# A change to a kernel

A Trainium2 kernel in raw Bass. Each change is traced through the code before it is run; then its result is given, and at the end why.

## The inputs

From the reference program:

~~~python
D_MODEL = 1024
BATCH = 1
SEQ = 256
DEPTH = 2
GRID_W = 64
CTX_LEN = 256
HEAD_DIM = 64
ATT_Q_HEADS = 8
ATT_KV_HEADS = 2
ATT_WINDOW = 128
ATT_BLOCK = 128
RET_HEADS = 4
RET_CHUNK = 128
RET_K_SCALE = HEAD_DIM ** -0.5
CONV_CH = 256
CONV_WIDTH = 31
ROPE_BASE = 10000.0
ROPE_FREQS = HEAD_DIM // 4
D_ATT = ATT_Q_HEADS * HEAD_DIM
D_RET = RET_HEADS * HEAD_DIM
D_MIX = D_ATT + D_RET + CONV_CH
ATT_KV_W = ATT_KV_HEADS * HEAD_DIM
C_ATT_K = 0
C_ATT_V = C_ATT_K + ATT_KV_W
C_RET_K = C_ATT_V + ATT_KV_W
C_RET_V = C_RET_K + D_RET
KV_COLS = C_RET_V + D_RET
C_ATT_Q = KV_COLS
C_RET_Q = C_ATT_Q + D_ATT
C_RET_G = C_RET_Q + D_RET
C_CONV = C_RET_G + D_RET
IN_COLS = C_CONV + 2 * CONV_CH
D_FF = 2816
N_EXPERTS = 8
TOP_K = 2
D_FF_EXPERT = 3584
N_DENSE = (DEPTH + 1) // 2
N_MOE = DEPTH // 2
EPS = 1e-6
NEG_INF = -1e30
kernel_name = 'hybrid_parallel_heads_dit_block'
~~~

The reference program's inputs, by name, type and shape:

~~~text
x: float32 [1, 256, 1024]
c: float32 [1, 1024]
ctx: float32 [1, 256, 1024]
c_ctx: float32 [1024]
ada_w: float32 [2, 1024, 6144]
ada_b: float32 [2, 6144]
norm1_w: float32 [2, 1024]
norm2_w: float32 [2, 1024]
w_in: float32 [2, 1024, 2304]
w_out: float32 [2, 1024, 1024]
q_norm_w: float32 [2, 64]
k_norm_w: float32 [2, 64]
attn_sink: float32 [2, 8]
ret_decay_f: float32 [2, 4]
ret_decay_b: float32 [2, 4]
ret_gn_w: float32 [2, 256]
conv_w: float32 [2, 31, 256]
conv_b: float32 [2, 256]
conv_ln_w: float32 [2, 256]
conv_ln_b: float32 [2, 256]
ffn_w_gate: float32 [1, 1024, 2816]
ffn_w_up: float32 [1, 1024, 2816]
ffn_w_down: float32 [1, 2816, 1024]
router_w: float32 [1, 1024, 8]
moe_w_gate: float32 [1, 8, 1024, 3584]
moe_w_up: float32 [1, 8, 1024, 3584]
moe_w_down: float32 [1, 8, 3584, 1024]
~~~

## The kernel

This version passes the check below. Parts that the changes do not touch are left out, as marked.

~~~python
from contextlib import ExitStack
import concourse.bass as bass
from concourse import mybir
ALU = mybir.AluOpType
ACT = mybir.ActivationFunctionType
AX = mybir.AxisListType
F32 = mybir.dt.float32
F32R = mybir.dt.float32r
I32 = mybir.dt.int32
P = 128
D_MODEL, SEQ, CTX_LEN, DEPTH = 1024, 256, 256, 2
HEAD_DIM, Q_HEADS, KV_HEADS, RET_HEADS = 64, 8, 2, 4
# ... lines 13 to 18 left out
NT = 2 * TT
C_K, C_V, C_RK, C_RV, C_Q, C_RQ, C_RG, C_CONV, IN_COLS = 0, 128, 256, 512, 768, 1280, 1536, 1792, 2304
# ... lines 21 to 53 left out
    part = np.arange(P)
# ... lines 55 to 97 left out
def build(nc, io, place):
    ctx = ExitStack()
    with ctx:
# ... lines 101 to 110 left out
        _, YS_t = phase(("gap_ys", TT * D_MODEL, F32), ("YS", 2 * D_MODEL, F32R))
# ... lines 112 to 156 left out
        bank = [ctx.enter_context(nc.psum_tensor(f"bank{i}", [P, 512], F32)) for i in range(8)]
        VB, AB, OB = bank[0:4], bank[4:7], bank[7]
        rows_bank = (OB, VB[3], VB[3])
# ... lines 160 to 162 left out
        ident = table("identity")
# ... lines 164 to 166 left out
        KB = 256
        raw_t, parts_t = phase(("raw", 32 * KB, F32), ("parts", 64 * KB, F32R))
        row_t = [None] * 3
        for group, row_kb in ((0, 92), (1, 27), (2, 27)):
            _, row_t[group] = phase((f"gap_row{group}", row_kb * KB, F32), (f"row{group}", SLICE, F32))
        _, RT_t = phase(("gap_RT", 76 * KB, F32), ("RT", 8 * KB, F32))
        _, more0_t, _, more1_t = phase(("gap_more0", 104 * KB, F32), ("more0", 8 * KB, F32), ("gap_more1", 8 * KB, F32), ("more1", 8 * KB, F32))
        _, PT_t = phase(("gap_PT", 64 * KB, F32), ("PT", 8 * KB, F32))
        _, CA0_t = phase(("gap_CA0", 92 * KB, F32), ("CA0", 2 * KB, F32))
        _, distance_t = phase(("gap_distance", 80 * KB, F32), ("distance", 4 * KB, F32))
        CBW = SEQ + CONV_WIDTH - 1
        (_, AD_t, CB_t, AKT, _, decay_t, SC_t, gb, _, VW_t, hTr_t, proj_t, QK_t, RO_t, ST_t, mask_t) = phase(
# ... lines 179 to 182 left out
        _, heads_t, _, hTf_t, _, xn_t = phase(
            ("gap_heads", 96 * KB, F32), ("heads", 8 * KB, F32), ("gap_hTf", 24 * KB, F32), ("hTf", 16 * KB, F32),
            ("gap_xn", 12 * KB, F32), ("xn", 16 * KB, F32))
        _, SG_t, YG_t, _, HFr_t, HF_t = phase(
            ("gap_sg", 88 * KB, F32), ("SG", 4 * KB, F32), ("YG", 4 * KB, F32), ("gap_hfr", 32 * KB, F32),
            ("HFr", 44 * KB, F32R), ("HF", 4 * KB, F32))
        _, XEr_t, HTr_t, SA_t, ACC_t, PA_t, XF_t, HE_t, SCAT_t, _, SGE_t, GBX = phase(
# ... lines 190 to 192 left out
        _, xnx_t = phase(("gap_xnx", 24 * KB, F32), ("xnx", 8 * KB, F32))
        _, hx0_t, _, hx1_t = phase(("gap_hx0", 88 * KB, F32), ("hx0", 4 * KB, F32), ("gap_hx1", 80 * KB, F32), ("hx1", 4 * KB, F32))
        _, hxc_t = phase(("gap_hxc", 72 * KB, F32), ("hxc", 8 * KB, F32))
# ... lines 196 to 209 left out
        PT = PT_t[:, :].rearrange("p (b k) -> p b k", b=4)
# ... lines 211 to 224 left out
        RT = RT_t[:, :].rearrange("p (b t n) -> p b t n", b=4, t=NT)
# ... lines 226 to 247 left out
        YS = YS_t[:, :].rearrange("p (two n) -> p two n", two=2)
# ... lines 249 to 255 left out
        rows_out, cols_full, vectors_full = sem("modulation_rows_ready"), sem("modulation_columns_full"), sem("vectors_full")
# ... lines 257 to 303 left out
        v_step, a_step, p_step = sem("vector_step"), sem("scalar_step"), sem("gpsimd_step")
# ... lines 305 to 331 left out
        def cols(w, a, b, k0=0, k1=KT):
            return w[k0 * P:k1 * P, a:b].rearrange("(k p) n -> p k n", p=P)
        IN_SLICES = [(C_Q, C_RQ), (0, 384), (384, 768), (C_RQ, C_CONV), (C_CONV, IN_COLS)]
        HALVES = ((0, KT // 2), (KT // 2, KT))
# ... lines 336 to 340 left out
        ADA_FIRST = [0, 2 * EARLY, 2 * EARLY + 2 * ADA_SLICES, 4 * ADA_SLICES]
# ... lines 342 to 344 left out
        def ada_item(layer, s, half, r):
            w = io["ada_w"][layer][:, s * SLICE:(s + 1) * SLICE].rearrange("(p k) n -> p k n", k=KT)
            k0, k1 = HALVES[half]
            order_in.append((True, len(adas)))
            adas.append((w[:, k0:k1, :], s, half, r))
# ... lines 350 to 358 left out
        for layer in range(DEPTH):
# ... lines 360 to 363 left out
            for a, b in IN_SLICES:
                for k0, k1 in HALVES:
                    split_item([cols(io["w_in"][layer], a, b, k0, k1)], k1 - k0, b - a, n % 2, (n + layer) % 2)
# ... lines 367 to 369 left out
            for h in range(2):
                for k0, k1 in HALVES:
                    split_item([cols(io["w_out"][layer], h * SLICE, (h + 1) * SLICE, k0, k1)],
                               k1 - k0, SLICE, n % 2, (n + layer) % 2)
# ... lines 374 to 413 left out
        def _(pe):
# ... lines 415 to 417 left out
            def open_v(name=None):
                n = n_v[0]
                n_v[0] += 1
                turn_v[0] = (turn_v[0] + 1) % ring_v[0]
                b = VB[turn_v[0]]
                if turn_v[0] in user_v:
                    pe.wait_ge(v_done, user_v[turn_v[0]] + 1)
                user_v[turn_v[0]] = n
                v_bank.append(b)
                if name:
                    job[name] = n
                return b
            def next_a(name, free, count):
                n = n_a[0]
                n_a[0] += 1
                i = n % len(AB)
                if i in user_a:
                    pe.wait_ge(*user_a[i])
                user_a[i] = (free, count)
                a_bank.append(AB[i])
                if name:
                    full[name] = n
                return AB[i]
            def open_a(name=None):
                d_a[0] += 1
                if name:
                    job[name] = d_a[0] - 1
                return next_a(name, a_done, d_a[0])
            def open_mix(layer, t, half):
                mixed[layer, t, half] = len(mixed) + 1
                return next_a(("mix", layer, t, half), mix_lo, len(mixed))
            def next_item():
                n = n_i[0]
                n_i[0] += 1
                _, k, width, _, s = items[n]
                pe.wait_ge(lo_ready, n + 1)
                hi, lo = (parts[:, s, i, 0:k * width].rearrange("p (k n) -> p k n", k=k) for i in range(2))
                return n, hi, lo
            def part_used(n, mm):
                n_u[0] += 1
                mm.then_inc(slot_used, 1)
                last_use[n] = (slot_used, n_u[0])
            def three(out, st, mv, start, stop):
# ... lines 461 to 466 stand in the diff
                n_h[0] += 1
                group = 0 if n < ADA_FIRST[1] else 1 if n < ADA_FIRST[2] else 2
                opening, closing = n == ADA_FIRST[group], n + 1 == ADA_FIRST[group + 1]
                _, s, half, r = adas[n]
                pe.wait_ge(raw_loaded[r], 16 * ada_loaded[n])
                w = ada_slot(r)
                b = rows_bank[group]
                c0 = COND_PAD - 2 * s
                for j in range(KT // 2):
                    mm = nc.tensor.matmul(b[32 * j:32 * j + 32, :], cond[:, half * KT // 2 + j, c0:c0 + 32], w[:, j, :],
                                          start=opening, stop=closing)
                mm.then_inc(ada_used, 1)
            def fold_rows(group):
                c0, c1 = ((0, 2 * EARLY), (0, ADA_COLS), (2 * EARLY, ADA_COLS))[group]
                fold = table("fold")[:, c0:c1]
                bias = table("bias_mixed" if group == 1 else "bias_same")[0:2 * ADA_SLICES, c0:c1]
                for j in range(SLICE // P):
                    out = OB[:, ADA_COLS * j + c0:ADA_COLS * j + c1]
                    nc.tensor.matmul(out, row[group][:, j * P:(j + 1) * P], fold, start=True, stop=False)
                    mm = nc.tensor.matmul(out, biasr[:, j * P:(j + 1) * P], bias, start=False, stop=True)
                mm.then_inc(cols_full, 1)
            def turn_vectors():
                after(small_in, 16 * N_COLUMNS)
                nc.tensor.transpose(OB[:, 96:96 + 2 * KT + 2], vrows[:, :], ident[0:2 * KT + 2, 0:2 * KT + 2])\
                    .then_inc(vectors_full, 1)
            def turn_normalized(streams, first_chunk=0, last_chunk=KT):
                if first_chunk == 0:
                    after(xn_ready, TT * len(streams))
                for kp, s in [(kp, s) for kp in range(KT // 2) for s in streams][first_chunk:last_chunk]:
                    b = open_v(("normalized", n_norm[0], kp, s)) if s == 0 else open_a(("normalized", n_norm[0], kp, s))
                    for kk in range(2):
                        for t in range(TT):
                            k = 2 * kp + kk
                            mm = nc.tensor.transpose(b[:, (kk * TT + t) * P:(kk * TT + t + 1) * P],
                                                     xn[:, s * TT + t, k * P:(k + 1) * P], ident)
                    mm.then_inc(v_full if s == 0 else a_full, 1)
                if last_chunk >= len(streams) * KT // 2:
                    n_norm[0] += 1
            def turn_stream(s):
                after(xn_ready, TT)
                for kp in range(KT // 2):
                    name = ("stream", s, kp)
                    b = open_v(name) if s else open_a(name)
                    for kk in range(2):
                        for t in range(TT):
                            k = 2 * kp + kk
                            src = xn[:, TT + t, k * P:(k + 1) * P] if s else xnx[:, t, k * P:(k + 1) * P]
                            mm = nc.tensor.transpose(b[:, (kk * TT + t) * P:(kk * TT + t + 1) * P], src, ident)
                    mm.then_inc(v_full if s else a_full, 1)
            def project_in(layer):
                for a, b_ in IN_SLICES[:-1]:
                    if a == C_RQ:
# ... lines 519 to 524 stand in the diff
                            if a == C_Q and t % TT == 0:
                                after(h_lo, KT // 4)
                            if layer and t == TT and a == 0 and k0 == 0:
                                after(h_lo, KT // 2)
                            if layer and t == 1 and a == C_Q and k0:
                                turn_stream(1)
                            tok = slice(t * P, (t + 1) * P)
                            for k in range(k0, k1):
                                mm = three(outs[t][:, 0:b_ - a], (hTr[:, 0, k, tok], hTr[:, 1, k, tok]),
                                           (hi[:, k - k0, :], lo[:, k - k0, :]), k == 0, k == KT - 1)
                            if k1 == KT:
                                mm.then_inc(v_full if t % 2 == 0 else a_full, 1)
                        if k0 == 0:
                            part_used(n, mm)
                    last_use[n] = (a_full, n_a[0])
            def conv_slice(layer):
                cols_ = (SEQ + CTX_LEN) if layer == 0 else SEQ
                bank_ = VB[3]
                loaded, done = {}, 0
                for ct in range(2):
                    for half in (1, 0):
                        if done:
                            pe.wait_ge(conv_gone, CONV_OUTS * layer + done)
                        else:
                            pe.wait_ge(v_done, user_v[3] + 1)
                        done += 1
                        c0 = half * CONV_CH + ct * P
                        for k in range(KT):
                            if k // 4 not in loaded:
                                loaded[k // 4] = next_item()
                            n, hi, lo = loaded[k // 4]
                            mm = three(bank_[:, 0:cols_], (hi[:, k % 4, c0:c0 + P], lo[:, k % 4, c0:c0 + P]),
# ... lines 557 to 564 left out
            def turn_heads(layer):
                b = open_v(("taps", layer))
                for ct in range(2):
                    mm = nc.tensor.transpose(b[:, ct * 32:ct * 32 + CONV_WIDTH],
                                             convwr[:, ct * P:(ct + 1) * P], ident[0:CONV_WIDTH, 0:CONV_WIDTH])
# ... lines 570 to 572 left out
                for t in tiles_of(layer):
                    b = open_v()
                    for i, c in enumerate((C_RQ, C_RQ + P, C_RK, C_RK + P)):
                        mm = nc.tensor.transpose(b[:, i * P:(i + 1) * P], proj[:, t, c:c + P], ident)
                    mm.then_inc(v_full, 1)
            def turn_qk(layer):
                bk = OB
                for t in range(NT):
# ... lines 581 to 583 left out
                    if t in tiles_of(layer):
                        for r in range(4):
                            mm = nc.tensor.transpose(b[:, r * P:(r + 1) * P],
                                                     QK[:, t, 2 * r:2 * r + 2, :].rearrange("p h d -> p (h d)"), ident)
                        mm.then_inc(a_full, 1)
                    mm = nc.tensor.transpose(bk[:, t * P:(t + 1) * P],
                                             QK[:, t, 8:10, :].rearrange("p h d -> p (h d)"), ident)
                    mm.then_inc(att_done, 1)
            def states():
                b = open_v()
# ... lines 594 to 601 left out
            def retention(layer, conv):
                pieces = 1 if layer == 0 else 2
                def scores(s, h):
                    b = open_v(("decayed", layer, s, h))
# ... lines 606 to 612 left out
                def apply(s, h, outs):
                    pe.wait_ge(v_done, job[("decayed", layer, s, h)] + 1)
                    for it in range(TT):
                        for jt in range(TT):
                            mm = nc.tensor.matmul(outs[it][:, h * 64:(h + 1) * 64],
# ... lines 618 to 623 left out
                for s in ((0, 1) if layer == 0 else (0,)):
                    for _ in range(pieces):
# ... lines 626 to 628 left out
                    outs = [open_a(("inner", layer, s)), open_a()]
                    for h in range(RET_HEADS):
# ... lines 631 to 633 left out
                        for _ in range(pieces):
                            next(conv)
                        apply(s, h, outs)
                assert next(conv, None) is None
                turn_qk(layer)
                for t in range(TT):
                    b = open_v()
# ... lines 641 to 644 left out
            def turn_attended(layer, t):
                b = open_mix(layer, t, 0)
                for i in range(4):
                    c = C_Q + i * P
                    mm = nc.tensor.transpose(b[:, i * P:(i + 1) * P], proj[:, t, c:c + P], ident)
                mm.then_inc(a_full, 1)
            def attention(layer):
# ... lines 652 to 655 left out
                def scores(n):
                    t, r, g = its[n]
                    b = open_v()
                    k0 = 0 if t < TT else SEQ
                    nc.tensor.matmul(b[:, k0:2 * SEQ], AQT[64 * g:64 * g + 64, r, t, :], AKT[64 * g:64 * g + 64, k0:],
                                     start=True, stop=True).then_inc(v_full, 1)
                def turn(n):
# ... lines 663 to 665 left out
                    for kb in range(0 if t < TT else TT, NT):
                        mm = nc.tensor.transpose(b[:, kb * P:(kb + 1) * P], SC[:, n % 4, kb * P:(kb + 1) * P], ident)
                    mm.then_inc(a_full, 1)
                def values(n):
# ... lines 670 to 675 left out
                    for kb in range(first, NT):
                        mm = nc.tensor.matmul(OB[:, head * 64:(head + 1) * 64], PT[:, n % 4, kb * P:(kb + 1) * P],
# ... lines 678 to 681 left out
                for m in range(last + 2):
# ... lines 683 to 693 left out
                    if m < last:
                        for _ in range(ADA_ITEMS[layer][m]):
                            ada_product()
                    if m in range(CONV_TURN[layer], CONV_TURN[layer] + len(tiles_of(layer)) // 2):
                        turn_conv(layer, m - CONV_TURN[layer])
            def turn_conv(layer, pair):
                pe.wait_ge(tap_done, CONV_WIDTH * (layer + 1))
                pe.wait_ge(pool_tap, (CONV_WIDTH - 1) * (layer + 1))
                b = open_v()
                for i in range(TT):
                    for ct in range(2):
                        mm = nc.tensor.transpose(b[:, (2 * i + ct) * P:(2 * i + ct + 1) * P], CA[ct][:, pair, i * P:(i + 1) * P], ident)
                mm.then_inc(v_full, 1)
            def turn_rest(layer):
                after(act_mix)
                for t in order_of(layer):
                    b = open_mix(layer, t, 1)
                    for i in range(4):
                        c = C_RQ + i * P
                        mm = nc.tensor.transpose(b[:, i * P:(i + 1) * P], proj[:, t, c:c + P], ident)
                    mm.then_inc(a_full, 1)
            def spread_gate(group, streams):
                for s in streams:
                    for half in range(2):
                        b = open_a()
                        for i in range(4):
                            c = group * KT + half * 4 + i
                            mm = nc.tensor.matmul(b[:, i * P:(i + 1) * P], ada[:, c, s:s + 1].broadcast_to([P, P]), ident,
                                                  start=True, stop=True)
                        mm.then_inc(a_full, 1)
            def project_out(layer):
                tiles = order_of(layer)
                after(rows_out)
                ring_v[0] = len(VB)
                for half in range(2):
                    outs = {}
# ... lines 730 to 739 stand in the diff
                                           (hi[:, k - k0, :], lo[:, k - k0, :]), k == 0, k == KT - 1)
                            if k1 == KT:
                                mm.then_inc(v_full, 1)
                            if k0 == 0 and i == len(tiles) - 1:
                                part_used(n, mm)
                            if half == 0 and k0 == 0:
                                if i == 0:
                                    after(att_read)
                                    turn_attended(layer, tiles[-1])
                                if i == len(tiles) // 2 - 1:
                                    turn_rest(layer)
                                    fold_rows(layer + 1)
                            if half == 0 and k0 and i == 0:
                                after(mod2_ready)
                                spread_gate(2, (0, 1) if layer == 0 else (0,))
                                job[("gates", layer)] = d_a[0] - 1
                    last_use[n] = (v_full, n_v[0])
                    if layer:
                        spread_gate(5, (0,))
                        project_last()
                        break
                job[("mixed", layer)] = n_v[0]
            def routed_banks(t):
                return open_v(("turned_low", t)), open_a(("turned_high", t))
            def turn_routed(t, banks):
                after(xn_ready)
                signals = [down_half, down_done] * CREDIT if t else []
                for k in range(KT):
                    mm = nc.tensor.transpose(banks[k // 4][:, (k % 4) * P:(k % 4 + 1) * P], xn[:, t, k * P:(k + 1) * P], ident)
                    if k % 4 == 3:
                        mm.then_inc(a_full if k // 4 else v_full, 1)
                    elif signals:
                        mm.then_inc(signals.pop(), 1)
            def project_last():
                held = []
                for t in range(TT):
                    banks = routed_banks(0) if t else None
                    out = open_v()
                    tok = slice(t * P, (t + 1) * P)
                    for k in range(KT):
                        if t == 0 and k % 4 == 0:
                            held.append(next_item())
                        if t and k == 6:
                            turn_routed(0, banks)
                        n, hi, lo = held[k // 4]
                        mm = three(out[:, :], (hTr[:, 0, k, tok], hTr[:, 1, k, tok]), (hi[:, k % 4, :], lo[:, k % 4, :]),
                                   k == 0, k == KT - 1)
                        if t and k == 3:
                            part_used(n, mm)
                    mm.then_inc(v_full, 1)
                last_use[n] = (v_full, n_v[0])
            def open_second(s):
                return [(open_a if kp % 2 else open_v)(("second", s, kp)) for kp in range(KT // 2)]
            def turn_second(s, banks):
                after(xn_ready, TT)
                for kp, b in enumerate(banks):
                    for kk in range(2):
                        for t in range(TT):
                            k = 2 * kp + kk
                            mm = nc.tensor.transpose(b[:, (kk * TT + t) * P:(kk * TT + t + 1) * P],
                                                     xn[:, s * TT + t, k * P:(k + 1) * P], ident)
                    mm.then_inc(a_full if kp % 2 else v_full, 1)
            def first_hidden():
                turn_second(1, open_second(1))
# ... lines 804 to 809 stand in the diff
                        for k in range(KT):
                            if half == 0 and k % (KT // 2) == 0:
                                after(h_lo, KT // 4)
                            mm = three(b[:, c], (hi[:, k, half * P:(half + 1) * P], lo[:, k, half * P:(half + 1) * P]),
                                       (hTr[:, 0, k, c], hTr[:, 1, k, c]), k == 0, k == KT - 1)
                        if s == 0:
                            mm.then_inc(v_full if half else a_full, 1)
                        elif half == 0:
                            turn_second(0, x_banks)
                last_use[n] = (v_full, n_v[0])
            def down_order(f0, f1, tiles):
                if f1 == HALF_FF:
                    return [(f, t) for t in tiles for f in range(f0, f1)]
                return [(f, t) for f in range(f0, f1) for t in tiles]
            def dense_ffn():
                first_hidden()
                for p0 in range(0, FF_TILES, HALF_FF):
                    for f in range(max(p0, 1), p0 + HALF_FF):
                        n, hi, lo = next_item()
                        for half in range(2):
                            b = open_a(("gate", f)) if half == 0 else open_v(("up", f))
                            c0 = half * P
                            for k in range(KT):
                                mm = three(b[:, :], (hi[:, k, c0:c0 + P], lo[:, k, c0:c0 + P]),
                                           (hTr[:, 0, k, :], hTr[:, 1, k, :]), k == 0, k == KT - 1)
                            mm.then_inc(a_full if half == 0 else v_full, 1)
                        last_use[n] = (v_full, n_v[0])
                    if p0 == 0:
                        spread_gate(5, (0, 1))
                        gate_rows_out = d_a[0]
                    if p0:
                        turn_vectors()
                    for half in range(2 if p0 == 0 else 1):
                        outs = [open_v() for _ in range(NT)]
                        for f0, f1 in ff_split:
# ... lines 845 to 849 left out
                            for f, t in down_order(f0, f1, range(NT)):
                                tok = slice(t * P, (t + 1) * P)
                                mm = three(outs[t][:, :], (HFr[:, 0, f, tok], HFr[:, 1, f, tok]),
                                           (hi[:, f - f0, :], lo[:, f - f0, :]), f == 0, f == HALF_FF - 1)
                                if f == HALF_FF - 1:
                                    mm.then_inc(v_full, 1)
                            if f1 < HALF_FF:
                                part_used(n, mm)
                            else:
                                last_use[n] = (v_full, n_v[0])
                held = []
                for s in range(2):
                    outs = [open_v() for _ in range(TT)]
                    for j, (f0, f1) in enumerate(ff_split):
                        if s == 0:
                            held.append(next_item())
                        n, hi, lo = held[j]
                        if s and f1 == HALF_FF:
                            turn_stream(0)
                        for f, t in down_order(f0, f1, range(TT)):
                            tok = slice((s * TT + t) * P, (s * TT + t + 1) * P)
                            mm = three(outs[t][:, :], (HFr[:, 0, f, tok], HFr[:, 1, f, tok]),
                                       (hi[:, f - f0, :], lo[:, f - f0, :]), f == 0, f == HALF_FF - 1)
                            if f == HALF_FF - 1:
                                mm.then_inc(v_full, 1)
                        if s and f1 < HALF_FF:
                            part_used(n, mm)
                    last_use[n] = (v_full, n_v[0])
            def routing():
                banks = routed_banks(1)
                b = open_v()
# ... lines 881 to 887 stand in the diff
                        mm = nc.tensor.matmul(b[:, t * N_EXPERTS:(t + 1) * N_EXPERTS], hTf[:, k, t * P:(t + 1) * P],
                                              routw[:, k, :],
                                              start=(k == 0), stop=(k == KT - 1))
# ... lines 891 to 896 stand in the diff
                nc.tensor.matmul(b[:, 8:16], table("ones"), chosen[:, 0, :], start=True, stop=False)
                nc.tensor.matmul(b[:, 8:16], table("before"), chosen[:, 1, :], start=False, stop=True)
                nc.tensor.matmul(b[:, 16:24], table("ones"), chosen[:, 0, :], start=True, stop=False)
                nc.tensor.matmul(b[:, 16:24], table("ones"), chosen[:, 1, :], start=False, stop=True).then_inc(v_full, 1)
            def experts(part):
                G, U, Y, T, M = bank[0], bank[1], bank[2:4], bank[4:6], bank[6:8]
                s0 = part * N_EXPERTS * EF_SLICES
                e0, j0 = part * N_EXPERTS, part * N_EXPERTS
                def gather(i, j):
                    pe.wait_ge(scatter_read, i * 8 + (4 * e0 + 1 + 4 * max(j - 1, 0)))
                    for k in range(KT):
                        for t in range(TT):
                            mm = nc.tensor.matmul(M[k // 4][:, (k % 4) * P:(k % 4 + 1) * P], xn[:, t, k * P:(k + 1) * P],
                                                  PA[:, t, bass.ds(i * 2 + j, 1), :].rearrange("p e s -> p (e s)"),
                                                  start=(t == 0), stop=(t == TT - 1))
                        if k % 4 == 3:
                            mm.then_inc(gather_full, 1)
                def scatter(i, ee, t):
                    if t == 0:
                        pe.wait_ge(st_ready, i * 2 + (e0 + ee + 1))
                        pe.wait_ge(y_ready, i * 4 + (2 * (e0 + ee) + 2))
                    for h in range(2):
                        if t:
                            pe.wait_ge(scatter_read, i * 8 + (4 * (e0 + ee) + 1 + h + 1))
                        for part_ in range(2):
                            mm = nc.tensor.matmul(M[h][:, :], SCAT[:, ee % 2, t * P:(t + 1) * P],
                                                  YS[:, part_, h * 512:(h + 1) * 512], start=part_ == 0, stop=part_ == 1)
                        mm.then_inc(scatter_full, 1)
                def turn_places():
                    pe.wait_ge(places, 2 * part + 2)
                    for q in range(PAIRS):
                        b = (T + M)[q]
                        for e in range(2):
                            for t in range(TT):
                                mm = nc.tensor.transpose(b[:, (e * TT + t) * P:(e * TT + t + 1) * P], PA[:, t, 2 * q + e, :], ident)
                        mm.then_inc(places_full, 1)
                def pair(i, opening, closing=False):
                    def weights(n):
                        pe.wait_ge(lo_ready, i * PAIR_ITEMS + (BASE + part * PAIRS * PAIR_ITEMS + n + 1))
                        return [parts[:, n % PARTS, j, :].rearrange("p (k n) -> p k n", n=SLICE) for j in range(2)]
                    def gate_or_up(g, n, b, half_used, full):
                        if g or not opening:
# ... lines 939 to 944 stand in the diff
                                k = 4 * half + kk
                                x = XEr[:, g // EF_SLICES, :, k, :]
                                mm = three(b[:, :], (x[:, 0, :], x[:, 1, :]), (hi[:, kk, :], lo[:, kk, :]), k == 0, k == KT - 1)
                            mm.then_inc(full if half else half_used, 1)
                    def turn(g):
                        pe.wait_ge(up_read, i * PAIR_SLICES + (s0 + g + 1))
                        if g >= 2 or not opening:
                            pe.wait_ge(ht_ready, i * PAIR_SLICES + (s0 + g - 1))
                        for j in range(4):
                            mm = nc.tensor.transpose(T[g % 2][:, j * P:(j + 1) * P], HE[:, g % 2, j * P:(j + 1) * P], ident)
                        mm.then_inc(h_turned, 1)
                    def down(g, n, halves=(0, 1), closing=False):
                        pe.wait_ge(ht_ready, i * PAIR_SLICES + (s0 + g + 1))
                        for half in halves:
                            hi, lo = (v.rearrange("p (j h) n -> p j h n", h=2) for v in weights(n + half))
                            for h in range(2):
                                for jj in range(2):
                                    j = 2 * half + jj
                                    x = HTr[:, g % 2, :, j * P:(j + 1) * P]
                                    mm = three(Y[h][:, :], (x[:, 0, :], x[:, 1, :]), (hi[:, jj, h, :], lo[:, jj, h, :]),
                                               g % EF_SLICES == 0 and j == 0, g % EF_SLICES == EF_SLICES - 1 and j == 3)
                                if closing and half and h == 0:
                                    mm.then_inc(y_left, 1)
                            mm.then_inc(down_done if half else down_half, 1)
                    n = 0
                    for g in range(PAIR_SLICES):
                        gate_or_up(g, n, G, gate_half, gate_full)
                        if g == 1 and opening:
                            pe.wait_ge(places_read, PAIRS * (part + 1))
                        if g >= 1:
                            turn(g - 1)
                        if g == 5:
                            gather(i, 1)
                        gate_or_up(g, n + 2, U, up_half, up_full)
                        n += 4
                        if g == 0 and opening:
                            turn_places()
                        if g in (1, 2) and not opening:
                            scatter(i, -1, g - 1)
                        if g in (EF_SLICES + 1, EF_SLICES + 2):
                            scatter(i, 0, g - EF_SLICES - 1)
                        if g >= 1 and not (closing and g == PAIR_SLICES - 1):
                            down(g - 1, n)
                            n += 2
                    if closing:
                        down(PAIR_SLICES - 2, n, (0,))
                        turn(PAIR_SLICES - 1)
                        down(PAIR_SLICES - 2, n, (1,))
                        down(PAIR_SLICES - 1, n + 2, closing=True)
                    else:
                        turn(PAIR_SLICES - 1)
                        gather(i, 2)
                        down(PAIR_SLICES - 1, n)
                def scatter_last():
                    e = N_EXPERTS - 1
                    pe.wait_ge(st_ready, e0 + e + 1)
                    for h in range(2):
                        pe.wait_ge(y_ready, 2 * (e0 + e) + h + 1)
                        for t in range(TT):
                            for part_ in range(2):
                                mm = nc.tensor.matmul((T if t else M)[h][:, :], SCAT[:, e % 2, t * P:(t + 1) * P],
                                                      YS[:, part_, h * 512:(h + 1) * 512], start=part_ == 0, stop=part_ == 1)
# ... lines 1007 to 1012 stand in the diff
                for i in range(1, PAIRS):
                    pair(i, False, i == PAIRS - 1)
                scatter_last()
            after(tables_in, 16)
            for layer in range(DEPTH):
                streams = (0, 1) if layer == 0 else (0,)
                if layer == 0:
                    after(cond_ready)
                    for i in range(2 * EARLY):
                        ada_product()
                        if i:
                            turn_normalized((0, 1), i - 1, i)
                    after(bias_in, 16)
                    after(rows_out)
                    fold_rows(0)
                    turn_vectors()
                    turn_normalized((0, 1), KT - 1, KT)
                project_in(layer)
                conv = conv_slice(layer)
                next(conv), next(conv)
                turn_heads(layer)
                next(conv), next(conv)
                states()
                next(conv), next(conv)
                retention(layer, conv)
                attention(layer)
                project_out(layer)
                if layer == 0:
                    dense_ffn()
            routing()
            experts(0)
            after(most_ready)
            over = pe.value_load(mosti[0:1, 0:1], min_val=0, max_val=SEQ)
            with pe.If(over > P):
                experts(1)
        @block.sync
        def _(sp):
            sp.dma_start(cload[:, 0, :], io["c"].rearrange("b (p k) -> (b p) k", k=KT)).then_inc(c_in, 16)
            sp.dma_start(cload[:, 1, :], io["c_ctx"].rearrange("(p k) -> p k", k=KT)).then_inc(c_in, 16)
            sp.dma_start(const[:, :], io["shape_tables"][:, 0:nconst]).then_inc(tables_in, 16)
            sp.dma_start(X[:, 0:TT, :], io["x"].rearrange("b (t p) n -> p (b t) n", p=P)).then_inc(x_in, 16)
            sp.dma_start(X[:, TT:NT, :], io["ctx"].rearrange("b (t p) n -> p (b t) n", p=P)).then_inc(x_in, 16)
            holder = [None] * (RAW + 2)
            for is_ada, n in order_in:
                s = adas[n][3] if is_ada else items[n][3]
                if is_ada and s == RAW:
                    sp.wait_ge(conv_full, CONV_OUTS * (1 if n < ADA_FIRST[2] else 2))
                if holder[s] is not None:
                    was_ada, before = holder[s]
                    sp.wait_ge(ada_used if was_ada else lo_ready, before + 1)
                holder[s] = (is_ada, n)
                if is_ada:
                    sp.dma_start(ada_slot(s), adas[n][0]).then_inc(raw_loaded[s], 16)
                    continue
                srcs, k, width, _, _ = items[n]
# ... lines 1068 to 1111 left out
        def _(act):
# ... lines 1113 to 1122 left out
            def split_to(stop):
                while n_hi[0] < stop:
                    n = n_hi[0]
                    n_hi[0] += 1
                    _, k, width, r, s = items[n]
                    act.wait_ge(raw_loaded[r], 16 * split_loaded[n])
                    if holders[s] is not None:
# ... lines 1130 to 1204 left out
            def attention(layer, base):
# ... lines 1206 to 1219 left out
                for m in range(last + 1):
                    if m < last:
                        after(negm_ready)
                        for n in (2 * m, 2 * m + 1):
                            t, r, g = its[n]
                            head, turn = g * 4 + r, (n // 8) % 2
                            k0 = 0 if t < TT else SEQ
                            nc.scalar.activation(SC[:, n % 4, k0:], SC[:, n % 4, k0:], ACT.Exp, bias=negm[:, turn, head:head + 1],
# ... lines 1228 to 1231 left out
                    if m >= 1:
                        for n in (2 * m - 2, 2 * m - 1):
                            k0 = 0 if its[n][0] < TT else SEQ
# ... lines 1235 to 1237 left out
                            copy_out(PT[:, n % 4, k0:], b[:, k0:])
# ... lines 1239 to 1250 left out
            def experts(part):
                G, Y, T, M = bank[0], bank[2:4], bank[4:6], bank[6:8]
                s0, e0, j0 = part * N_EXPERTS * EF_SLICES, part * N_EXPERTS, part * N_EXPERTS
                def gathered(i, j):
                    act.wait_ge(gather_full, i * 4 + (2 * (j0 + j) + 1))
                    for k in range(4):
                        ins = nc.scalar.activation(XF[:, k, :], M[0][:, k * P:(k + 1) * P], ACT.Identity,
# ... lines 1258 to 1270 left out
                def pair(i, opening, closing=False):
                    def turned(g):
                        act.wait_ge(h_turned, i * PAIR_SLICES + (s0 + g + 1))
                        if g >= 2 or not opening:
                            act.wait_ge(down_done, i * PAIR_SLICES + (s0 + g - 1 + CREDIT))
                        nc.scalar.activation(HTr[:, g % 2, 0, :], T[g % 2][:, :], ACT.Copy).then_inc(ht_hi, 1)
                    if not opening:
# ... lines 1278 to 1282 left out
                    for g in range(PAIR_SLICES):
                        split_expert(i, n, part)
                        act.wait_ge(gate_full, i * PAIR_SLICES + (s0 + g + 1))
                        if g >= 2 or not opening:
                            act.wait_ge(up_read, i * PAIR_SLICES + (s0 + g - 1))
                        nc.scalar.activation(SGE[:, g % 2, :], G[:, :], ACT.Silu).then_inc(gate_read, 1)
# ... lines 1289 to 1296 left out
                        if g == 0 and opening:
                            for q in range(PAIRS):
                                act.wait_ge(places_full, PAIRS * part + q + 1)
                                nc.scalar.activation(SA[:, 2 * q:2 * q + 2, :], (T + M)[q][:, :].rearrange("p (e n) -> p e n", e=2),
# ... lines 1301 to 1312 left out
            for layer in range(DEPTH):
# ... lines 1314 to 1347 left out
                for s, (a, b_) in enumerate(IN_SLICES[:-1]):
# ... lines 1349 to 1444 left out
        def _(pool):
# ... lines 1446 to 1497 left out
        def _(dve):
# ... lines 1499 to 1503 left out
            def split_to(stop):
                while n_lo[0] < stop:
                    n = n_lo[0]
                    n_lo[0] += 1
                    _, k, width, r, s = items[n]
# ... lines 1509 to 1527 left out
            def ada_columns(group):
                s0, s1 = ((0, EARLY), (0, ADA_SLICES), (EARLY, ADA_SLICES))[group]
                after(cols_full)
                step(nc.vector.tensor_copy(ada[:, :, :].rearrange("p (s j) r -> p j s r", s=ADA_SLICES)[:, :, s0:s1, :],
                                           OB[:, 0:96].rearrange("p (j s r) -> p j s r", s=ADA_SLICES, r=2)[:, :, s0:s1, :]))
            def vectors():
                after(vectors_full)
                step(nc.vector.tensor_copy(vcols[:, :], OB[:, 96:96 + 2 * KT + 2]))
# ... lines 1536 to 1655 left out
            def projections(layer):
                W = first["in", layer]
                for n, (a, b_) in enumerate(IN_SLICES[:-1]):
# ... lines 1659 to 1692 left out
            def retention(layer, base):
                tiles = tiles_of(layer)
                next_tap = [0]
                def early_taps(count):
# ... lines 1697 to 1699 left out
                    for _ in range(count):
# ... lines 1701 to 1732 left out
                nc.vector.tensor_copy(AKT, OB[:, :]).then_inc(att_read, 1)
# ... lines 1734 to 1769 left out
            def attention(layer, base):
# ... lines 1771 to 1775 left out
                for m in range(last + 2):
                    if m < last:
                        r, turn = its[2 * m][1], (m // 4) % 2
                        k0 = 0 if its[2 * m][0] < TT else SEQ
                        for n in (2 * m, 2 * m + 1):
                            t, _, g = its[n]
# ... lines 1782 to 1785 left out
                            nc.vector.tensor_tensor_reduce(SC[:, n % 4, k0:], b[:, k0:], mask[:, t % TT, k0:], 1.0, 3 * BIG_NEG,
# ... lines 1787 to 1797 left out
                    if m >= READOUT[layer]:
                        for _ in range(2 if layer else 1):
# ... lines 1800 to 1806 left out
                    if m % 4 == 1 and m >= 5:
# ... lines 1808 to 1813 left out
                        tt(proj[:, tile, C_Q:C_RQ].rearrange("p (h d) -> p h d", d=HEAD_DIM), OB[:, :].rearrange("p (h d) -> p h d", d=HEAD_DIM),
                           per_group(rsum[:, turn, :], HEAD_DIM), ALU.mult).then_inc(att_read, 1)
                assert next(rest, None) is None and next(norm, None) is None
# ... lines 1817 to 1903 left out
            def experts(part):
                U, Y, T, M = bank[1], bank[2:4], bank[4:6], bank[6:8]
                comb = top[:, 5, :, :]
                s0, e0, j0 = part * N_EXPERTS * EF_SLICES, part * N_EXPERTS, part * N_EXPERTS
                def gathered(i, j):
                    dve.wait_ge(gather_full, i * 4 + (2 * (j0 + j) + 2))
                    for k in range(4, KT):
                        ins = nc.vector.tensor_scalar(XF[:, k, :], M[1][:, (k - 4) * P:(k - 3) * P], scl[:, 1, k, 0:1],
# ... lines 1912 to 1927 left out
                def add_scattered(i, ee, t):
                    for h in range(2):
# ... lines 1930 to 1932 left out
                        nc.vector.scalar_tensor_tensor(acc, M[h][:, :], share[:, ee % 2, t:t + 1], acc, ALU.mult, ALU.add)\
                            .then_inc(scatter_read, 1)
                def pair(i, opening, closing=False):
# ... lines 1936 to 1938 left out
                    if not opening:
# ... lines 1940 to 1944 left out
                    if not opening:
                        scatter_row(i, 0)
                    n = PARTS
                    for g in range(PAIR_SLICES):
                        split_expert(i, n, part)
                        if g == 1 and opening:
# ... lines 1951 to 1960 left out
                        if g >= 2 or not opening:
                            dve.wait_ge(h_turned, i * PAIR_SLICES + (s0 + g - 1))
                        tt(HE[:, g % 2, :], U[:, :], SGE[:, g % 2, :], ALU.mult).then_inc(up_read, 1)
                        if g in (1, 2) and not opening:
# ... lines 1965 to 1983 left out
                def last_out(e):
# ... lines 1985 to 1989 left out
                    for h in range(2):
                        c = slice(h * 512, (h + 1) * 512)
                        for t in range(TT):
                            n += 1
                            dve.wait_ge(scatter_full, n)
                            ins = nc.vector.scalar_tensor_tensor(ACC[:, t, c], (T if t else M)[h][:, :], share[:, e % 2, t:t + 1],
# ... lines 1996 to 2009 left out
                assert next(placing, None) is None
# ... lines 2011 to 2129 left out
~~~

## The check

Each version is built for the chip and then run in the instruction-level simulator with its race detector on. The run must end, and the outputs must be finite and agree with the reference within bounds. A version can fail by a data race, a semaphore race, a deadlock, NaN or inf, wrong values, a read of memory that it has not written, or a refusal by the build. The simulator fills memory that was never written with NaN and refuses most reads of bytes that still belong to an earlier tile.

## Change 1, to the kernel above

~~~diff
--- before.py
+++ after.py
@@ -461,6 +461,9 @@
                 nc.tensor.matmul(out, st[0], mv[0], start=start, stop=False)
                 nc.tensor.matmul(out, st[0], mv[1], start=False, stop=False)
                 return nc.tensor.matmul(out, st[1], mv[0], start=False, stop=stop)
+            def keep_busy(out, n):
+                for _ in range(n):
+                    nc.tensor.matmul(out, ident, ident, start=True, stop=True)
             n_h = [0]
             def ada_product():
                 n = n_h[0]
@@ -519,6 +522,8 @@
                         ring_v[0], turn_v[0] = 3, turn_v[0] % 3
                     tiles = range(NT) if layer == 0 or b_ <= C_Q else range(TT)
                     outs = [(open_v if t % 2 == 0 else open_a)(("in", layer, a, t)) for t in tiles]
+                    if layer == 0 and a == IN_SLICES[0][0]:
+                        keep_busy(outs[0][:, 0:P], 10)
                     for k0, k1 in HALVES:
                         n, hi, lo = next_item()
                         for t in tiles:
@@ -730,10 +735,12 @@
                     for k0, k1 in HALVES:
                         n, hi, lo = next_item()
                         for i, t in enumerate(tiles):
+                            if t not in outs:
+                                outs[t] = open_v()
+                            if half == 0 and k0 == 0 and i == 0:
+                                keep_busy(outs[t][:, 0:P], 11 if layer else 8)
                             if half == 0:
                                 pe.wait_ge(mix_lo, mixed[layer, t, k0 // 4])
-                            if t not in outs:
-                                outs[t] = open_v()
                             tok = slice(t * P, (t + 1) * P)
                             for k in range(k0, k1):
                                 mm = three(outs[t][:, :], (hTr[:, 0, k, tok], hTr[:, 1, k, tok]),
@@ -804,6 +811,7 @@
                 n, hi, lo = next_item()
                 x_banks = open_second(0)
                 outs = [open_a(("gate", 0)), open_v(("up", 0))]
+                keep_busy(outs[0][:, 0:P], 12)
                 for s in (1, 0):
                     c = slice(s * SEQ, (s + 1) * SEQ)
                     for half, b in enumerate(outs):
@@ -881,7 +889,9 @@
                 after(router_in, 16)
                 for t in range(TT):
                     if t:
+                        keep_busy(b[:, P:2 * P], 8)
                         turn_routed(1, banks)
+                        keep_busy(b[:, P:2 * P], 6)
                     pe.wait_ge(v_done, job[("turned_low", t)] + 1)
                     pe.wait_ge(a_done, job[("turned_high", t)] + 1)
                     for k in range(KT):
@@ -891,6 +901,7 @@
                 mm.then_inc(v_full, 1)
                 job["routed"] = n_v[0]
                 b = open_v()
+                keep_busy(b[:, P:2 * P], 11)
                 after(mask_ready)
                 chosen = top[:, 0, :, :]
                 nc.tensor.matmul(b[:, 0:8], table("before"), chosen[:, 0, :], start=True, stop=True)
@@ -939,6 +950,8 @@
                             pe.wait_ge(gate_read if b is G else up_read, i * PAIR_SLICES + (s0 + g))
                         for half in range(2):
                             hi, lo = weights(n + half)
+                            if g == 0 and b is G and opening and not (part or half):
+                                keep_busy(G[:, 0:P], 8)
                             if g % EF_SLICES == 0 and b is G:
                                 pe.wait_ge(xe_ready, i * 4 + (2 * (j0 + g // EF_SLICES) + half + 1))
                             for kk in range(4):
@@ -1007,6 +1020,8 @@
                             mm.then_inc(scatter_full, 1)
                 pe.wait_ge(v_done, n_v[0])
                 pe.wait_ge(a_done, d_a[0])
+                if not part:
+                    keep_busy(M[0][:, 0:P], 5)
                 pe.wait_ge(places, 2 * part + 1)
                 gather(0, 0)
                 pair(0, True)
~~~

### Trace

1. Hunks in order.
- H1: new `keep_busy(out, n)`: n PE matmuls `ident` x `ident` into `out`, each `start=True, stop=True`, no semaphore increment.
- H2: `project_in`, layer 0, slice C_Q: 10 into `outs[0][:, 0:P]` (a VB bank).
- H3: `project_out`: `open_v()` moves above the `mix_lo` wait; 8 or 11 into `outs[t][:, 0:P]` at half 0, k0 0, i 0.
- H4: `first_hidden`: 12 into `outs[0][:, 0:P]` (AB bank, "gate" 0).
- H5: `routing`, t = 1: 8 and 6 into `b[:, P:2P]`, around `turn_routed(1, banks)`.
- H6: second routing bank: 11 into `b[:, P:2P]` before `after(mask_ready)`.
- H7: `gate_or_up`: 8 into `G[:, 0:P]` = bank[0], first slice of part 0.
- H8: `experts(0)`: 5 into `M[0][:, 0:P]` = bank[6] before the `places` wait.

2. H1, operands. `ident = table("identity")` is [128,128] in SBUF; the output is 128 fp32 columns of one bank. Is fp32 legal here? `spread_gate` uses `ident` as the moving operand of a plain matmul, and `table("ones")` stands as the stationary one at line 897; the matmul loads fp32 weights itself. Is `ident` loaded? `after(tables_in, 16)` precedes the layer loop and every call. No new memory, no new counts. The Trainium skill, "PSUM — Partial Sum Buffer", states that a start matmul clears the written bits of the whole 2 KiB bank on the quadrants written, so each call must fall outside an open accumulation group in its bank, and inside PE's ownership of that bank.

3. H2. Tiles 0..3; `outs[0]` comes from `open_v`, which holds `pe.wait_ge(v_done, user_v[turn_v[0]] + 1)` when the bank has a previous user. In layer 0 the earlier users are the normalized chunks, all opened through `open_v`; `rows_bank[0]` is OB, and VB[3] serves as a rows bank only for groups 1 and 2, later. The filler writes columns 0:128; then `three(outs[0][:, 0:512], ..., k == 0, ...)` starts anew, clears the bits and overwrites 0:512. The Trainium skill, "TensorE: Matmul & The Clock Gate", states matmuls start and finish in program order, so the filler lands first. All use the full 128 rows, so no row-tile conflict arises. Closed.

4. H3, the swap. Old order: wait `mix_lo`, then wait `v_done`. New order: `v_done`, then `mix_lo`. Both still precede the first `three`, and no PE increment lies between them in either order, since the filler increments nothing. Nothing that DVE needs for either count is delayed, so no cycle forms. The number of `open_v` calls and `turn_v` are unchanged.

5. H3, the filler. `ring_v[0] = len(VB)` readmits VB[3], whose other users were the conv slice and `rows_bank[1]`/`[2]`. Could the first bank be VB[3] while another engine still reads it? During attention the ring is 3, so `turn_v` is 0, 1 or 2 and the next bank is 1, 2 or 3; VB[3] is possible. The rows in VB[3] are covered by `after(rows_out)` at the top of `project_out`, before the filler. The conv reads: every conv piece after the first of its layer waits on `conv_gone` for the one before; the ada products that opened VB[3] during attention already came after the conv's last piece on PE, and the lines that order them (652 to 655) are left out. The filler follows those products and `after(rows_out)`, so it needs nothing from `mix_lo`, which guards SBUF `hTr`. Then `k == 0` restarts the group over `[:, :]`.

6. H4. `open_a(("gate", 0))` waits `pe.wait_ge(*user_a[i])`. AB has three banks: `open_second(0)` takes two (kp 1, 3), gate takes the third, so the filler touches neither `x_banks` entry. Loop: s = 1 writes columns 256:512, starting at k = 0; s = 0 writes 0:256, starting at k = 0. The filler at 0:128 precedes both groups and is overwritten by s = 0. ACT reads only after `a_full`, incremented on the last s = 0 matmul. The skipped wait is `after(h_lo, ...)`, which guards `hTr` only.

7. H5, the filler between groups. The `open_v` bank of `banks = routed_banks(1)` and `b = open_v()` are consecutive turns of a ring of 4, hence different banks; the other of `banks` comes from `open_a`, an AB bank. The filler then clears the bank's bits. Is the t = 0 result lost? Only bits are cleared; data at 0:8 stays, and no later matmul writes 0:8. The filler writes 128:256. t = 1 starts its own group at 8:16 with `start=(k == 0)`, after the second filler; no filler lies inside k = 0..7. Does DVE read `b` meanwhile? The single `mm.then_inc(v_full, 1)` stands outside the t loop, after both fillers, so DVE has no licence to read before it. The logits occupy 0:16; the DVE lines are left out. `turn_routed`'s increments stay on their own transposes.

8. H6. `open_v()` waits for the bank's previous reader. Filler at 128:256, then groups at 0:8, 8:16 and 16:24, each opening with `start=True`; `v_full` rides on the last one. All filler precedes every group. The data written is the finite identity.

9. H8, in execution order before H7. bank[6] = AB[2]. The filler follows `pe.wait_ge(v_done, n_v[0])` and `pe.wait_ge(a_done, d_a[0])`, which cover every `open_v` and `open_a` job. What of an `open_mix` user, freed by `mix_lo`? PE waited on `mixed[layer, t, k0 // 4]` for every tile and both halves in `project_out(1)`, so those reads are known complete. The skipped waits are `places` (guards PA in SBUF) and `scatter_read >= 0*8 + 0 + 1 + 0 = 1`. What does that first count guard? It precedes writes to M[0] and M[1]. bank[6] has no reader outside the AB ring in the printed code before `experts`; bank[7] = OB does: DVE `vectors()` and `ada_columns` read it. The filler touches bank[6] alone. Then `gather(0, 0)`: k = 0..3 each start at `t == 0` on columns k*128, overwriting 0:128 first; ACT reads after `gather_full`.

10. H7. G = bank[0] = VB[0]. With g = 0 and opening, the `gate_read` wait is skipped; the bank is free by `v_done >= n_v[0]` from step 9. Condition `opening and not (part or half)` limits it to part 0, half 0, i = 0. Filler, then the `xe_ready` wait (SBUF XEr), then k = 0 starts over `b[:, :]`. Half 1 (k = 4..7) gets no filler, so the group stays intact. ACT's Silu reads G after `gate_full`. `places_full` banks are 4..7, not 0. Inside `pe.If`, part 1 gains nothing.

11. Weighing. No count changes, no group is broken, every filler follows a wait that frees its bank, and every skipped wait guards SBUF or another bank. The riskiest new accesses are the write to bank[6] ahead of the `scatter_read` wait, closed by `pe.wait_ge(a_done, d_a[0])`, and the possible VB[3] write in `project_out`, closed by `after(rows_out)`. The H5 bit-clear falls between groups. The forecast is a pass.

Verdict before the run: it passes the check (chance of passing: 88 in 100).

### Result

The version passed the check. It also gave the right result on a Trainium2 chip.

## Why change 1 passed

A near version failed with a data race:

~~~text
PsumBankConflict: PSUM bank conflict (core 0): DVE READ(bank7) and the earlier PE WRITE(bank7) both use PSUM bank 7, partitions 0-31, and nothing orders them: the earlier instruction is PE instruction #76 and engine DVE is only synchronized with PE instructions through #69.
Prior Instruction I-141 :  PE Matmult out=[dt.float32@bank7_set+384:[[512, 128], [1, 128]]] in=[dt.float32@const_set:[[856, 128], [1, 128]], dt.float32@const_set:[[856, 128], [1, 128]]] start_tensor_calc=True stop_tensor_calc=True tile_size=(128, 128) tile_position=(0, 0) 
[cut]
~~~

From that version to this one:

~~~diff
--- before.py
+++ after.py
@@ -523,4 +523,6 @@
                     tiles = range(NT) if layer == 0 or b_ <= C_Q else range(TT)
                     outs = [(open_v if t % 2 == 0 else open_a)(("in", layer, a, t)) for t in tiles]
+                    if layer == 0 and a == IN_SLICES[0][0]:
+                        keep_busy(outs[0][:, 0:P], 10)
                     for k0, k1 in HALVES:
                         n, hi, lo = next_item()
@@ -1040,7 +1042,5 @@
                     fold_rows(0)
                     turn_vectors()
-                    keep_busy(OB[:, 3 * P:4 * P], 7)
                     turn_normalized((0, 1), KT - 1, KT)
-                    keep_busy(OB[:, 3 * P:4 * P], 11)
                 project_in(layer)
                 conv = conv_slice(layer)
~~~

The filler matmuls carry no increment, so each is safe only in a bank that PE already owns and that no reader touches until a later PE increment. The rule comes from the Trainium skill, "PSUM — Partial Sum Buffer": two engines in one bank and quadrant collide even on different columns, so the guard is per bank.

The exposed spot is the idle gap before layer 0's input projection. This version fills `outs[0][:, 0:P]`, behind `pe.wait_ge(v_done, user_v[turn_v[0]] + 1)` in `open_v`; the bank's next `v_full` rides on the last `three` matmul, after the filler.

The near version used `keep_busy(OB[:, 3 * P:4 * P], 7)` directly after `turn_vectors()`. The message shows that write: I-141, `bank7_set+384`, both inputs `const_set`. `cols_full` and `vectors_full` had already been incremented, releasing DVE to read `OB[:, 0:96]` and `OB[:, 96:96 + 2 * KT + 2]`. DVE is synchronized through #69 while the write is #76; seven instructions, 70 to 76, match the count 7, so the reader is likely `vectors()`. Columns 384:512 are disjoint from 96:114, which does not help. `turn_vectors()` and the DVE reads stand in the passing version too, with no printed PE write to OB following at that point. The near version on a chip: not run; the skill page gives a collision error if the accesses overlap.

The trace in hindsight. Steps 3 and 9 decided it: each filler lands behind the wait that frees its bank, and step 9 named OB as a bank with DVE readers outside the rings, the very place the near version broke.

Step 6 holds; its "neither `x_banks` entry" counts only the two AB entries: `x_banks` has four entries, two in AB and two in VB, none the gate bank.

Step 5 rested on left-out attention lines and the unseen meaning of `rows_out` for VB[3]; step 7 on left-out DVE reads; step 2's fp32 legality on similar use. The passing check, with a right result on the chip, settles these for the runs made.

To carry over. When adding increment-free filler matmuls in raw Bass, check for each target bank that PE has waited for its last reader and that no earlier PE increment has already released another engine to read any column of that bank.
